# Rescheduling the tail of attention and the second PLE projection around the output projection, with small moves in the first GEMM pair and the layer-0 output loop

A Trainium2 kernel in raw Bass, reviewed for correctness before it was run.

## The reference

~~~python
import math
import jax, jax.numpy as jnp
from jax import lax
import numpy as np
D_MODEL = 2048
BATCH = 1
SEQ = 256
DEPTH = 2
PLE_DIM = 256
D_A = D_MODEL // 2
A_GROUPS = 8
CONV_A_WIDTH = 31
D_B = D_MODEL // 2
RG_HEADS = 8
RG_HEAD_DIM = D_B // RG_HEADS
CONV_B_WIDTH = 4
RG_C = 8.0
SB_HEADS = 16
SB_HEAD_DIM = D_MODEL // SB_HEADS
BLOCK_Q = 128
D_FF = 4 * D_MODEL
N_EVEN = (DEPTH + 1) // 2
N_ODD = DEPTH // 2
EPS = 1e-6
D_IN_REC = 2 * D_A + 2 * D_B
kernel_name = "hybrid_conformer_rglru_stickbreaking_trunk"
def rms_norm(x, g):
    xf = x.astype(jnp.float32)
    y = xf * lax.rsqrt(jnp.mean(xf * xf, axis=-1, keepdims=True) + EPS)
    return (y * g.astype(jnp.float32)).astype(x.dtype)
def layer_norm(x, g, b):
    xf = x.astype(jnp.float32)
    mu = jnp.mean(xf, axis=-1, keepdims=True)
    var = jnp.mean(jnp.square(xf - mu), axis=-1, keepdims=True)
    y = (xf - mu) * lax.rsqrt(var + EPS)
    return (y * g.astype(jnp.float32) + b.astype(jnp.float32)).astype(x.dtype)
def causal_depthwise_conv(x, w, b):
    k_width = w.shape[0]
    out = lax.conv_general_dilated(
        x, w[:, None, :].astype(x.dtype), window_strides=(1,), padding=[(k_width - 1, 0)],
        dimension_numbers=("NWC", "WIO", "NWC"), feature_group_count=x.shape[-1])
    return out + b
def rg_lru(x, w_a, b_a, w_x, b_x, lam):
    bsz, seq, ch = x.shape
    xh = x.reshape(bsz, seq, RG_HEADS, RG_HEAD_DIM)
    r = jax.nn.sigmoid(jnp.einsum("bshi,hij->bshj", xh, w_a).reshape(bsz, seq, ch) + b_a)
    i = jax.nn.sigmoid(jnp.einsum("bshi,hij->bshj", xh, w_x).reshape(bsz, seq, ch) + b_x)
    log_a = -RG_C * r.astype(jnp.float32) * jax.nn.softplus(-lam.astype(jnp.float32))
    a = jnp.exp(log_a)
    mult = jnp.sqrt(-jnp.expm1(2.0 * log_a))
    u = mult * (i * x).astype(jnp.float32)
    def combine(c1, c2):
        a1, u1 = c1
        a2, u2 = c2
        return a1 * a2, a2 * u1 + u2
    _, h = lax.associative_scan(combine, (a, u), axis=1)
    return h.astype(x.dtype)
def conv_recurrent_mixer(hn, w_in, conv_a_w, conv_a_b, ln_a_g, ln_a_b,
                         conv_b_w, conv_b_b, w_rg_a, b_rg_a, w_rg_x, b_rg_x, rg_lambda, w_out):
    u = hn @ w_in
    a_val, a_gate, xr, gr = jnp.split(u, [D_A, 2 * D_A, 2 * D_A + D_B], axis=-1)
    ya = a_val * jax.nn.sigmoid(a_gate)
    ya = causal_depthwise_conv(ya, conv_a_w, conv_a_b)
    ya = jax.nn.silu(layer_norm(ya, ln_a_g, ln_a_b))
    xr = causal_depthwise_conv(xr, conv_b_w, conv_b_b)
    yb = rg_lru(xr, w_rg_a, b_rg_a, w_rg_x, b_rg_x, rg_lambda) * jax.nn.gelu(gr)
    return jnp.concatenate([ya, yb], axis=-1) @ w_out
def stick_breaking_attention(q, k, v):
    bsz, nh, seq, dh = q.shape
    n_blocks = seq // BLOCK_Q
    scale = 1.0 / math.sqrt(dh)
    q_blocks = q.reshape(bsz, nh, n_blocks, BLOCK_Q, dh).transpose(2, 0, 1, 3, 4)
    key_pos = jnp.arange(seq)
    def one_block(args):
        q_blk, blk_idx = args
        z = jnp.einsum("bhqd,bhkd->bhqk", q_blk, k,
                       preferred_element_type=jnp.float32) * scale
        q_pos = blk_idx * BLOCK_Q + jnp.arange(BLOCK_Q)
        mask = key_pos[None, :] < q_pos[:, None]
        log_one_minus = jnp.where(mask, -jax.nn.softplus(z), 0.0)
        key_axis = log_one_minus.ndim - 1
        tail = lax.cumsum(log_one_minus, axis=key_axis, reverse=True) - log_one_minus
        log_w = jax.nn.log_sigmoid(z) + tail
        w = jnp.where(mask, jnp.exp(log_w), 0.0)
        return jnp.einsum("bhqk,bhkd->bhqd", w.astype(v.dtype), v)
    out = lax.map(one_block, (q_blocks, jnp.arange(n_blocks)))
    return out.transpose(1, 2, 0, 3, 4).reshape(bsz, nh, seq, dh)
def stick_breaking_mixer(hn, w_qkv, w_o):
    bsz, seq, _ = hn.shape
    qkv = hn @ w_qkv
    q, k, v = jnp.split(qkv, 3, axis=-1)
    to_heads = lambda t: t.reshape(bsz, seq, SB_HEADS, SB_HEAD_DIM).transpose(0, 2, 1, 3)
    o = stick_breaking_attention(to_heads(q), to_heads(k), to_heads(v))
    o = o.transpose(0, 2, 1, 3).reshape(bsz, seq, D_MODEL)
    return o @ w_o
def squared_relu_mlp(hn, w_up, w_down):
    return jnp.square(jax.nn.relu(hn @ w_up)) @ w_down
def setup_inputs(seed: int = 0) -> dict:
    key = jax.random.key(seed)
    ks = jax.random.split(key, 32)
    f32 = jnp.float32
    nrm = lambda k, shape, fan_in: jax.random.normal(k, shape, f32) * (fan_in ** -0.5)
    gain = lambda k, shape: 1.0 + 0.05 * jax.random.normal(k, shape, f32)
    small = lambda k, shape: 0.02 * jax.random.normal(k, shape, f32)
    a_c = jax.random.uniform(ks[16], (N_EVEN, D_B), f32, 0.9, 0.999)
    a0 = a_c ** (1.0 / RG_C)
    rg_lambda = jnp.log(a0) - jnp.log1p(-a0)
    return {
        "x": jax.random.normal(ks[0], (BATCH, SEQ, D_MODEL), f32),
        "p": jax.random.normal(ks[1], (DEPTH, BATCH, SEQ, PLE_DIM), f32),
        "norm_mix_g": gain(ks[2], (DEPTH, D_MODEL)),
        "norm_mlp_g": gain(ks[3], (DEPTH, D_MODEL)),
        "norm_ple_g": gain(ks[4], (DEPTH, D_MODEL)),
        "norm_f_g": gain(ks[5], (D_MODEL,)),
        "w_in_rec": nrm(ks[6], (N_EVEN, D_MODEL, D_IN_REC), D_MODEL),
        "conv_a_w": nrm(ks[7], (N_EVEN, CONV_A_WIDTH, D_A), CONV_A_WIDTH),
        "conv_a_b": small(ks[8], (N_EVEN, D_A)),
        "ln_a_g": gain(ks[9], (N_EVEN, D_A)),
        "ln_a_b": small(ks[10], (N_EVEN, D_A)),
        "conv_b_w": nrm(ks[11], (N_EVEN, CONV_B_WIDTH, D_B), CONV_B_WIDTH),
        "conv_b_b": small(ks[12], (N_EVEN, D_B)),
        "w_rg_a": nrm(ks[13], (N_EVEN, RG_HEADS, RG_HEAD_DIM, RG_HEAD_DIM), RG_HEAD_DIM),
        "b_rg_a": small(ks[14], (N_EVEN, D_B)),
        "w_rg_x": nrm(ks[15], (N_EVEN, RG_HEADS, RG_HEAD_DIM, RG_HEAD_DIM), RG_HEAD_DIM),
        "b_rg_x": small(ks[17], (N_EVEN, D_B)),
        "rg_lambda": rg_lambda,
        "w_out_rec": nrm(ks[18], (N_EVEN, D_A + D_B, D_MODEL), D_A + D_B),
        "w_qkv": nrm(ks[19], (N_ODD, D_MODEL, 3 * D_MODEL), D_MODEL),
        "w_o_attn": nrm(ks[20], (N_ODD, D_MODEL, D_MODEL), D_MODEL),
        "w_mlp_up": nrm(ks[21], (DEPTH, D_MODEL, D_FF), D_MODEL),
        "w_mlp_down": nrm(ks[22], (DEPTH, D_FF, D_MODEL), D_FF),
        "w_ple_proj": nrm(ks[23], (DEPTH, PLE_DIM, D_MODEL), PLE_DIM),
        "w_ple_gate": nrm(ks[24], (DEPTH, D_MODEL, D_MODEL), D_MODEL),
    }
def reference(x, p, norm_mix_g, norm_mlp_g, norm_ple_g, norm_f_g, w_in_rec, conv_a_w, conv_a_b,
              ln_a_g, ln_a_b, conv_b_w, conv_b_b, w_rg_a, b_rg_a, w_rg_x, b_rg_x, rg_lambda,
              w_out_rec, w_qkv, w_o_attn, w_mlp_up, w_mlp_down, w_ple_proj, w_ple_gate):
    h = x
    for i in range(DEPTH):
        j = i // 2
        hn = rms_norm(h, norm_mix_g[i])
        if i % 2 == 0:
            mix = conv_recurrent_mixer(hn, w_in_rec[j], conv_a_w[j], conv_a_b[j], ln_a_g[j], ln_a_b[j],
                                       conv_b_w[j], conv_b_b[j], w_rg_a[j], b_rg_a[j], w_rg_x[j],
                                       b_rg_x[j], rg_lambda[j], w_out_rec[j])
        else:
            mix = stick_breaking_mixer(hn, w_qkv[j], w_o_attn[j])
        h = h + mix
        h = h + squared_relu_mlp(rms_norm(h, norm_mlp_g[i]), w_mlp_up[i], w_mlp_down[i])
        gate = jax.nn.sigmoid(rms_norm(h, norm_ple_g[i]) @ w_ple_gate[i])
        h = h + (p[i] @ w_ple_proj[i]) * gate
    return rms_norm(h, norm_f_g)
_drawn_inputs = setup_inputs
def setup_inputs(seed=0):
    import zlib
    import numpy as np
    out = dict(_drawn_inputs(seed))
    spreads = {}
    factors = {'norm_ple_g': 7.326, 'conv_a_b': 3.157, 'ln_a_b': 6.832, 'b_rg_a': 52.824, 'b_rg_x': 29.04}
    for name, (base, spread) in spreads.items():
        noise = np.random.default_rng([zlib.crc32(name.encode()), seed]).standard_normal(out[name].shape)
        drawn = base * np.exp(spread * noise) if base else spread * noise
        out[name] = __import__('jax').numpy.asarray(drawn.astype(out[name].dtype))
    for name, factor in factors.items():
        out[name] = (out[name] * factor).astype(out[name].dtype)
    return out
~~~

## The kernel before

This version passed the check below.

Parts that the change does not touch are left out, as marked.

~~~python
from contextlib import ExitStack
import concourse.bass as bass
from concourse import mybir
P = 128
D = 2048
T = 256
FF = 4 * D
PLE = 256
DA = D // 2
DB = D // 2
CA = 31
CB = 4
DH = 128
NT = D // P
NG = D // T
CHUNK = 1024
NRAW = 4
NSPL = 8
EPS = 1e-6
PAD_A = CA - 1
PAD_B = CB - 1
XRP = PAD_B + T + 1
ALU = mybir.AluOpType
ACT = mybir.ActivationFunctionType
F32 = mybir.dt.float32
F32R = mybir.dt.float32r
AX_X = mybir.AxisListType.X
G_REC, C_REC = 0, 2
C_RG = 8
G_GLU, C_GLU = 8, 34
G_OUTB, C_OUTB = 16, 66
G_PLE0, C_PLE0 = 24, 82
G_OUTA, C_OUTA = 32, 87
G_MLP0, C_MLP0 = 40, 103
G_GATE0, C_GATE0 = 104, 359
G_QKV, C_QKV = 112, 391
# ... lines 37 to 40 left out
CHUNKS = 812
H_OUTB, H_OUTA, H_MLP0, H_GATE0, H_OUT1, H_MLP1, H_GATE1 = 0, 8, 16, 48, 56, 64, 96
NDG = 14
CA_PE = 24
CSTEPS = 39
LAM_STEPS = 17
GAIN = 0
CONV_A_W = GAIN + 7 * NT
CONV_A_B = CONV_A_W + 8 * CA
LN_G = CONV_A_B + 8
LN_B = LN_G + 8
CONV_B_W = LN_B + 8
CONV_B_B = CONV_B_W + 8 * CB
RG_BA = CONV_B_B + 8
RG_BX = RG_BA + 8
LAMBDA = RG_BX + 8
NPAR = LAMBDA + 8
def trunk(nc, xT, pT, par, w_in, w_rg_a, w_rg_x, w_out, w_qkv, w_o, w_up, w_down, w_proj, w_gate, outT):
    with ExitStack() as ctx:
        def sb(name, shape, dt=F32):
            return ctx.enter_context(nc.sbuf_tensor(name, shape, dt))
        def sem(name):
            return ctx.enter_context(nc.semaphore(name))
# ... lines 64 to 81 left out
        XA = sb("XA", [P, NT, 2, T], F32R)
        with nc.sbuf_tensor("glu", [P, 8, PAD_A + T], F32) as glu, \
                nc.sbuf_tensor("xrp", [P, 2, XRP], F32) as xrp, \
                nc.sbuf_tensor("rest", [P, 8 * 2 * T - 8 * (PAD_A + T) - 2 * XRP], F32), \
                nc.sbuf_tensor("rg", [P, 8, 2, T], F32) as rg:
            pass
        XB = sb("XB", [P, NT, 2, T], F32R)
        with nc.sbuf_tensor("qk0", [P, 2, 2, 2, T], F32R) as qk0, nc.sbuf_tensor("v0", [P, 2, 2, T], F32R) as v0, \
                nc.sbuf_tensor("te", [P, 2, 384], F32) as te:
            pass
        pp = sb("pp", [P, NT, T])
        with nc.sbuf_tensor("wrg", [P, 2, 4, 2, 256], F32R) as wrg:
            pass
        with nc.sbuf_tensor("mlt", [P, 8, T], F32) as mlt, nc.sbuf_tensor("dec", [P, 8, T], F32) as dec:
            pass
        with nc.sbuf_tensor("y", [P, 8, T], F32) as y, nc.sbuf_tensor("y2", [P, T], F32) as y2, \
                nc.sbuf_tensor("dg", [P, NDG, P], F32) as dg, nc.sbuf_tensor("ident", [P, P], F32) as ident:
# ... lines 99 to 104 left out
        ps = ctx.enter_context(nc.psum_tensor("ps", [P, 4, 512], F32))
        Z = ctx.enter_context(nc.psum_tensor("Z", [P, 2, 512], F32))
        O = ctx.enter_context(nc.psum_tensor("O", [P, 2, 512], F32))
# ... lines 108 to 193 left out
        def _(sp):
# ... lines 195 to 212 left out
            def mlp(layer, m):
                def up(f, i):
                    for s in range(2):
                        load_group(m + 4 * s, f * 8 + i, w_up[layer], f * D + i * 512 + 256 * s)
                def down(f):
                    with sp.Fori(0, 4) as i:
                        for s in range(2):
# ... lines 220 to 224 left out
                with sp.Fori(1, 4) as f:
                    with sp.Fori(0, 4) as i:
                        up(f, i)
                    down(f)
            def square(m, w):
                load_pair(m, w, (0, 256))
                with sp.Fori(1, 4) as i:
# ... lines 232 to 307 left out
        def _(pe):
            def chunk(b, m, it, x, kt0, first, last, tokens_out=False, releases=1):
                pe.wait_ge(lo_ready, it * 8 + (m + 1))
                w = spl[:, m % NSPL, :, :, :]
                for q in range(4):
                    kt, start, stop = kt0 + q, first and q == 0, last and q == 3
                    for o in range(2):
# ... lines 315 to 318 left out
                        else:
                            pe.matmul(ps[:, b + o, :], w[:, q, 0, c], x[:, kt, :, :], start=start, stop=False)
                            mm = pe.matmul(ps[:, b + o, 0:256], w[:, q, 1, c], x[:, kt, 0, :], start=False, stop=stop)
                mm.then_inc(chunk_used, releases)
            def gemm(g, gi, m, it, x, tiles=None, rows=(0, 4, 8, 12), tokens_out=False, mid=None):
                if counts(g - 1, gi):
                    pe.wait_ge(sum_ready, gi + (g - 1))
                for j, row in enumerate(rows):
                    if mid is not None and j == len(rows) // 2:
                        mid()
                    if tiles is not None:
                        pe.wait_ge(*tiles[j])
                    chunk(2 * (g % 2), m + j, it, x, row, j == 0, j == len(rows) - 1, tokens_out)
            def first_pair(g, m, x, tiles, stat=None, releases=1):
                for j in range(4):
                    pe.wait_ge(*tiles[j])
                    for s in range(2):
                        if j == 0 and g + s > 1:
                            pe.wait_ge(sum_ready, g + s - 1)
                        if j == 3 and s == 1 and stat is not None:
                            stat()
                        chunk(2 * s, m + 2 * j + s, 0, x, 4 * j, j == 0, j == 3,
                              releases=releases if j == 3 and s == 1 else 1)
            def stats(n, columns=False):
                pe.wait_ge(sq_folded, 16 * (n + 1))
                if n > 0:
                    pe.wait_ge(rstd_ready, n)
                mm = pe.matmul(Z[:, 0, 0:256], onesD[:, :], nacc[:, :], start=True, stop=True)
                if columns:
                    for t in range(2):
                        mm = pe.matmul(Z[:, 0, 256 + t:257 + t], nacc[:, t * P:(t + 1) * P], onesD[:, 0:1],
                                       start=False, stop=True, skip_group_check=True)
                mm.then_inc(stat_ready, 1)
            def after_res(f):
                return [(res_tiles, f + 2 * j + 2) for j in range(4)]
            def ple(g, m, layer, units):
                for u in units:
                    c, b = m + 1 + u // 2, 2 * (u % 2)
# ... lines 357 to 380 left out
            def suffix_sums(pr, i):
# ... lines 382 to 388 left out
                mm.then_inc(logw_ready, 1)
            def values(pr, i, s):
                v = vv[s]
                pe.wait_ge(qk_split, i * 6 + (3 * pr + 3))
                pe.wait_ge(w_split, i * 2 + (pr + 1))
                if counts(pr, i):
                    pe.wait_ge(att_tiles, i * 2 + pr)
                for e in range(2):
                    hc = slice(e * P, (e + 1) * P)
# ... lines 398 to 403 left out
            def mlp(g, m, x, hid, f_in, norm, u):
                first_pair(g, m, x, after_res(f_in), lambda: stats(norm))
                with pe.Fori(1, 4) as i:
                    for s in range(2):
# ... lines 408 to 411 left out
                             [(up_tiles, u + 2 * j + 2) for j in range(4)])
                with pe.Fori(1, 4) as f:
                    with pe.Fori(0, 4) as i:
                        for s in range(2):
                            gemm(g + s, f * 16 + i * 2, m + 4 * s, f * 8 + i, x)
                    with pe.Fori(0, 4) as i:
                        for s in range(2):
                            gemm(g + 8 + s, f * 16 + i * 2, m + 32 + 4 * s, f * 8 + i, hid,
                                 [(up_tiles, f * 8 + (u + 2 * j + 2)) for j in range(4)])
            def square(g, m, x, tiles):
                first_pair(g, m, x, tiles)
                with pe.Fori(1, 4) as i:
                    for s in range(2):
                        gemm(g + s, i * 2, m + 4 * s, i, x, tiles)
            def after_norm(g, m, x, f_in, norm):
                first_pair(g, m, x, after_res(f_in), lambda: stats(norm))
                with pe.Fori(1, 4) as i:
                    for s in range(2):
                        gemm(g + s, i * 2, m + 4 * s, i, x)
            pe.wait_ge(consts_ready, 1)
            first_pair(G_REC, 0, XA, after_res(0), lambda: stats(0), releases=3)
            def rg_head(pair, j):
                B = (Z, O)[j]
                if j == 0:
                    pe.wait_ge(xr_tiles, pair + 1)
                if pair > 0:
                    pe.wait_ge(rg_sum, 2 * pair + j - 1)
                for a in range(2):
                    x, w = XB[:, 8 + 2 * pair + j, :, :], wrg[:, a, pair, :, j * P:(j + 1) * P]
                    pe.matmul(B[:, a, :], w[:, 0, :], x, start=True, stop=False)
                    mm = pe.matmul(B[:, a, 0:256], w[:, 1, :], x[:, 0, :], start=False, stop=True)
                mm.then_inc(rg_done, 1)
            pe.wait_ge(lo_ready, C_RG + 2)
            for i in range(1, 4):
                for s in range(2):
                    gemm(G_REC + 2 * i + s, 0, C_REC + 8 * i + 4 * s, 0, XA)
                    rg_head(i - 1, s)
            rg_head(3, 0)
            rg_head(3, 1)
            def conv(pair, count, tap, n):
                if tap == 0:
                    pe.wait_ge(glu_ready, pair + 1)
                for k in range(tap, tap + n):
                    pe.wait_ge(dg_ready, count + (k + 1))
                    pe.matmul(O[:, 0, 0:256], dg[:, k % NDG, :], glu[:, bass.ds(pair * 2 + 1, 1), k:k + T],
                              start=(k == 0), stop=(k == CA_PE - 1), skip_group_check=True).then_inc(dg_used, 1)
            gemm(G_GLU, 0, C_GLU, 0, XA)
            pe.wait_ge(rg_sum, 8)
# ... lines 460 to 466 left out
            def ln_mean(n):
                pe.wait_ge(ln_part, n)
                pe.matmul(Z[:, 0, 0:256], onesA[:, :], nacc[:, :], start=True, stop=True).then_inc(ln_stat, 1)
            for s in range(NG):
                gemm(G_OUTB + s, 0, C_OUTB + 2 * s, 0, XB, [(yb_tiles, 1)] * 2, (8, 12),
# ... lines 472 to 475 left out
            with pe.Fori(0, 2) as i:
                for s in range(4):
                    gemm(G_OUTA + s, i * 4, C_OUTA + 2 * s, i, XB, [(ya_tiles, 1), (ya_tiles, 2)], (0, 4))
            mlp(G_MLP0, C_MLP0, XA, XB, 8, 1, 0)
            after_norm(G_GATE0, C_GATE0, XA, 16, 2)
            def pair(s, i, first):
                g, m = G_QKV + 3 * s, C_QKV + 12 * s
                if first:
                    first_pair(g, m, XB, after_res(24), lambda: stats(3, columns=True))
                else:
                    gemm(g, i * 6, m, i * 3, XB)
                    gemm(g + 1, i * 6, m + 4, i * 3, XB, mid=lambda: suffix_sums(s - 1, i))
                gemm(g + 2, i * 6, m + 8, i * 3, XB, tokens_out=True,
                     mid=None if first else lambda: values(s - 1, i, (s - 1) % 2))
                scores(s, i, s)
            pair(0, 0, True)
            pair(1, 0, False)
            with pe.Fori(1, 4) as i:
                pair(0, i, False)
                pair(1, i, False)
            ple(G_PLE1, C_PLE1, 1, range(4))
            suffix_sums(7, 0)
            ple(G_PLE1, C_PLE1, 1, range(4, 8))
            values(7, 0, 1)
            square(G_OUT1, C_OUT1, XA, [(att_tiles, 2 * j + 2) for j in range(4)])
            mlp(G_MLP1, C_MLP1, XB, XA, 32, 4, 32)
            after_norm(G_GATE1, C_GATE1, XB, 40, 5)
            stats(6)
        @block.scalar
        def _(act):
            def copy(out, in_, scale=1.0):
                return act.activation(out, in_, ACT.Copy, scale=scale)
            def split(m, it=0):
                if m < CHUNKS:
# ... lines 510 to 512 left out
                    copy(spl[:, m % NSPL, :, 0, :], raw[:, m % NRAW, :, :]).then_inc(hi_ready, 1)
            def period(m, it, k=4):
                for q in range(k):
                    split(m + NSPL + q, it)
            def split_rg(j):
                m = C_RG + j
                act.wait_ge(raw_landed[m % NRAW], 16 * (m // NRAW + 1))
                copy(wrg[:, j, :, 0, :], raw[:, m % NRAW, :, :]).then_inc(hi_ready, 1)
            def take_cross(g, gi, ready):
                if counts(g, gi):
                    act.wait_ge(sum_ready, gi + g)
                act.wait_ge(*ready)
                b = 2 * (g % 2)
                copy(cross[:, :, :], ps[:, b:b + 2, 256:512]).then_inc(cross_copied, 1)
            def group_done(m, it):
                return chunk_used, it * 8 + (m + 4)
            def group(g, gi, m, it, first=False, later=0):
                if not first:
                    period(m, it, 4 - later)
                    take_cross(g, gi, group_done(m, it))
                else:
                    s, m = g % 2, m - 4 * (g % 2)
                    for q in range(7 * s, 7 + s):
                        split(m + NSPL + q)
                    take_cross(g, 0, (chunk_used, m + 7 + s))
            def norm(n, columns=False):
                act.wait_ge(stat_ready, n + 1)
                r = act.activation(rB[:, :], Z[:, 0, 0:256], ACT.Sqrt, bias=epsb[:, :])
                if columns:
                    r = act.activation(rC[:, :], Z[:, 0, 256:258], ACT.Sqrt, bias=epsb[:, :])
                r.then_inc(root_ready, 1)
            def squares(t0):
                act.activation(tv[:, :, :], h[:, bass.ds(t0, 2), :], ACT.Square).then_inc(sq_ready, 1)
            def res_his(t0, n, X):
                for j in range(2):
                    r = act.activation(X[:, bass.ds(t0 + j, 1), 0, :], h[:, bass.ds(t0 + j, 1), :], ACT.Identity,
                                       scale=gain(n, t0 + j))
                r.then_inc(res_hi, 1)
            def residual(hidx, t0, n, X):
                act.wait_ge(res_ready, hidx + 1)
                squares(t0)
                if X is not None:
                    res_his(t0, n, X)
                else:
# ... lines 557 to 560 left out
                    r.then_inc(out_scaled, 1)
            def up(g, gi, m, it, u, t0, hid, norm_n=None, first=False):
                group(g, gi, m, it, first)
                if norm_n is not None:
                    norm(norm_n)
                act.wait_ge(up_relu, u + 1)
                act.activation(tv[:, :, :], tv[:, :, :], ACT.Square).then_inc(up_sq, 1)
                act.wait_ge(up_sq, u + 1)
                copy(hid[:, bass.ds(t0, 2), 0, :], tv[:, :, :]).then_inc(up_hi, 1)
            def gate(g, gi, m, it, k, hidx, t0, n, X, norm_n=None, first=False):
                group(g, gi, m, it, first, 2)
                if norm_n is not None:
                    norm(norm_n)
                if not first:
                    split(m + 2 + NSPL, it)
                act.wait_ge(gate_scaled, k + 1)
                act.activation(tv[:, :, :], tv[:, :, :], ACT.Sigmoid).then_inc(gate_sig, 1)
                if not first:
                    split(m + 3 + NSPL, it)
                residual(hidx, t0, n, X)
            def out_groups(g, m, hidx, n, X, first=False):
                if first:
                    for s in range(2):
                        group(g + s, 0, m + 4 * s, 0, True)
                        residual(hidx + s, 2 * s, n, X)
                with act.Fori(1 if first else 0, 4) as i:
                    for s in range(2):
                        group(g + s, i * 2, m + 4 * s, i, later=1)
                        split(m + 4 * s + 3 + NSPL, i)
                        residual(i * 2 + (hidx + s), i * 4 + 2 * s, n, X)
            def mlp(g, m, u, hidx, norm_in, hid, n, X):
                for s in range(2):
                    up(g + s, 0, m + 4 * s, 0, u + s, 2 * s, hid, norm_in if s == 0 else None, True)
                with act.Fori(1, 4) as i:
                    for s in range(2):
                        up(g + s, i * 2, m + 4 * s, i, i * 2 + (u + s), i * 4 + 2 * s, hid)
                with act.Fori(0, 4) as i:
                    for s in range(2):
                        group(g + 8 + s, i * 2, m + 32 + 4 * s, i)
                with act.Fori(1, 3) as f:
                    with act.Fori(0, 4) as i:
# ... lines 602 to 645 left out
            def round_x(c):
                act.wait_ge(xr_step, c * 9 + 9)
                copy(XB[:, bass.ds(c * 2 + 8, 2), 0, :], pp[:, bass.ds(c * 2, 2), :]).then_inc(xr_hi, 1)
            def gelu_gate(c):
                act.wait_ge(gr_scaled, c + 1)
# ... lines 651 to 731 left out
            def glu_pair(c):
                for q in range(8):
                    tap_matrices(c - 1, c * CA_PE - CA_PE, 3 * q, 3)
                    split(C_GLU + NSPL + q, c)
                    if isinstance(c, int) and q == 4:
                        act.wait_ge(rg_vec, 6)
                        copy(XB[:, 8:16, 0, :], pp[:, 0:8, :]).then_inc(rg_act, 1)
                    if q % 4 == 3:
                        take_cross(G_GLU + q // 4, c * 2, group_done(C_GLU + q - 3, c))
# ... lines 741 to 743 left out
            with act.Fori(2, 4) as c:
                glu_pair(c)
            def ple_cross(g, m, layer, units):
                for u in units:
                    take_cross(g + u, 0, (ple_done, 7 * layer + u + 1) if u < 7 else (chunk_used, m + 5))
            for s in range(NG):
# ... lines 750 to 756 left out
                if s == 5:
                    act.wait_ge(ln_vec, 1)
                    act.activation(dec[:, :, :], y[:, :, :], ACT.Square).then_inc(ln_act, 1)
            ple_cross(G_PLE0, C_PLE0, 0, (0,))
            for k in range(2):
                act.wait_ge(ln_vec, 3 + k)
                for t in range(4 * k, 4 * k + 4):
                    r = act.activation(y[:, t, :], y[:, t, :], ACT.Silu, scale=par_col(LN_G + t), bias=par_col(LN_B + t))
                    if t == 4 * k + 1:
                        ple_cross(G_PLE0, C_PLE0, 0, (1 + 3 * k,))
                r.then_inc(ln_act, 1)
                ple_cross(G_PLE0, C_PLE0, 0, (2 + 3 * k,))
                act.wait_ge(ln_act, 3 + 2 * k)
                copy(XB[:, 4 * k:4 * k + 4, 0, :], y[:, 4 * k:4 * k + 4, :]).then_inc(ln_act, 1)
                ple_cross(G_PLE0, C_PLE0, 0, (3 + 3 * k,))
            ple_cross(G_PLE0, C_PLE0, 0, (7,))
            period(C_PLE0, 0, 5)
            with act.Fori(0, 2) as i:
                for s in range(4):
                    m = C_OUTA + 2 * s
                    take_cross(G_OUTA + s, i * 4, (chunk_used, i * 8 + (m + 2)))
                    split(m + NSPL, i)
                    act.wait_ge(res_ready, i * 4 + (H_OUTA + s + 1))
                    squares(i * 8 + 2 * s)
                    split(m + NSPL + 1, i)
                    res_his(i * 8 + 2 * s, 1, XA)
            mlp(G_MLP0, C_MLP0, 0, H_MLP0, 1, XB, 2, XA)
            gates(G_GATE0, C_GATE0, 0, H_GATE0, 2, 3, XB)
            def soft_exp(pr, i):
                act.wait_ge(z_ready, i * 2 + (pr + 1))
                act.activation(te[:, :, :], Z[:, :, 0:384], ACT.Abs).then_inc(z_abs, 1)
                act.wait_ge(z_abs, i * 2 + (pr + 1))
                act.activation(te[:, :, :], te[:, :, :], ACT.Exp, scale=-1.0).then_inc(z_exp, 1)
                act.wait_ge(z_exp, i * 2 + (pr + 1))
                act.activation(te[:, :, :], te[:, :, :], ACT.Ln, bias=1.0).then_inc(z_log, 1)
            def soft_round(pr, i):
                act.wait_ge(soft_ready, i * 2 + (pr + 1))
                copy(ws[:, :, 0, :], tl[:, :, :]).then_inc(soft_hi, 1)
            def weights_exp(pr, i):
                act.wait_ge(logw_cut, i * 2 + (pr + 1))
                act.activation(tl[:, :, :], te[:, :, :], ACT.Exp).then_inc(w_exp, 1)
            def weights_round(pr, i):
                act.wait_ge(w_ready, i * 2 + (pr + 1))
                copy(ws[:, :, 0, :], tl[:, :, :]).then_inc(w_hi, 1)
            def out_round(pr, i):
                act.wait_ge(o_ready, i * 2 + (pr + 1))
                copy(XA[:, bass.ds(i * 4 + 2 * pr, 2), 0, :], O[:, :, 0:256]).then_inc(o_hi, 1)
            def qkv(part, s, i, first=False):
                g, m = G_QKV + 3 * s + part, C_QKV + 12 * s + 4 * part
# ... lines 806 to 809 left out
                else:
                    for q in range(4):
                        if steps[q] is not None and not first:
                            steps[q](s - 1, i)
                        split(m + NSPL + q, i * 3)
                if not (first and part < 2):
                    take_cross(g, i * 6, group_done(m, i * 3))
                if first and part == 0:
                    norm(3, columns=True)
                act.wait_ge(qk_scaled, i * 6 + (3 * s + part + 1))
                out = vv[s][:, :, 0, :] if part == 2 else qk[s][:, part, :, 0, :]
                copy(out, tv[:, :, :]).then_inc(qk_hi, 1)
            for s in range(2):
                for part in range(3):
                    qkv(part, s, 0, first=(s == 0))
            with act.Fori(1, 4) as i:
                for s in range(2):
                    for part in range(3):
                        qkv(part, s, i)
            soft_exp(7, 0)
            ple_cross(G_PLE1, C_PLE1, 1, range(2))
            soft_round(7, 0)
            ple_cross(G_PLE1, C_PLE1, 1, range(2, 4))
            weights_exp(7, 0)
            ple_cross(G_PLE1, C_PLE1, 1, range(4, 6))
            weights_round(7, 0)
            ple_cross(G_PLE1, C_PLE1, 1, range(6, 8))
            period(C_PLE1, 0, 5)
            out_round(7, 0)
            out_groups(G_OUT1, C_OUT1, H_OUT1, 4, XB, True)
            mlp(G_MLP1, C_MLP1, 32, H_MLP1, 4, XA, 5, XB)
            gates(G_GATE1, C_GATE1, 8, H_GATE1, 5, 6, None)
            norm(6)
        @block.vector
        def _(dve):
            def split(m, it=0):
                if m < CHUNKS:
                    dve.wait_ge(hi_ready, it * 8 + (m + 1))
                    s = spl[:, m % NSPL, :, :, :]
                    dve.tensor_tensor(s[:, :, 1, :], raw[:, m % NRAW, :, :], s[:, :, 0, :].bitcast(F32),
                                      ALU.subtract).then_inc(lo_ready, 1)
            def split_rg(j):
                m = C_RG + j
                dve.wait_ge(hi_ready, m + 1)
                s = wrg[:, j, :, :, :]
                dve.tensor_tensor(s[:, :, 1, :], raw[:, m % NRAW, :, :], s[:, :, 0, :].bitcast(F32),
                                  ALU.subtract).then_inc(lo_ready, 1)
            def period(m, it, k=4):
                for q in range(k):
                    split(m + NSPL + q, it)
            def group(g, gi, m, it, first=False, later=0):
                if not first:
                    period(m, it, 4 - later)
                else:
                    s = g % 2
                    for q in range(7 * s, 7 + s):
                        split(m - 4 * s + NSPL + q)
                take_sum(g, gi)
            def lo_of(X, t0, n, v):
                return dve.tensor_tensor(X[:, bass.ds(t0, n), 1, :], v, X[:, bass.ds(t0, n), 0, :].bitcast(F32),
                                         ALU.subtract)
            def take_sum(g, gi, out=None):
                b = 2 * (g % 2)
                dve.wait_ge(cross_copied, gi + (g + 1))
                dve.tensor_tensor(tv[:, :, :] if out is None else out, cross[:, :, :], ps[:, b:b + 2, 0:256],
                                  ALU.add).then_inc(sum_ready, 1)
            def scaled(g, gi, out, done):
                dve.wait_ge(sum_ready, gi + (g + 1))
                dve.tensor_tensor(out, tv[:, :, :], bcast(rB[:, :], 2), ALU.mult).then_inc(done, 1)
            def norm(n, columns=False):
# ... lines 880 to 885 left out
            def clear(n):
# ... lines 887 to 889 left out
                dve.wait_ge(nacc_clear, n + 1)
            def fold(f):
                dve.wait_ge(sq_ready, f + 1)
                dve.tensor_tensor(tv[:, 0, :], tv[:, 0, :], tv[:, 1, :], ALU.add).then_inc(sq_folded, 1)
                dve.wait_ge(sq_folded, f * 2 + 1)
                dve.tensor_tensor(nacc[:, :], nacc[:, :], tv[:, 0, :], ALU.add).then_inc(sq_folded, 1)
                dve.wait_ge(sq_folded, f * 2 + 2)
            def res_los(f, t0, n, X):
                dve.wait_ge(res_hi, f + 1)
                for j in range(2):
# ... lines 900 to 903 left out
            def add_h(hidx, t0, first=False):
                if not first:
                    dve.wait_ge(res_ready, hidx - 7)
                ht = h[:, bass.ds(t0, 2), :]
                dve.tensor_tensor(ht, ht, tv[:, :, :], ALU.add).then_inc(res_ready, 1)
                dve.wait_ge(res_ready, hidx + 1)
            def residual(f, t0, n, X):
                fold(f)
                if X is not None:
                    res_los(f, t0, n, X)
            def up(g, gi, m, it, u, t0, hid, norm_n=None, first=False):
                group(g, gi, m, it, first)
                if norm_n is not None:
                    norm(norm_n)
                dve.wait_ge(sum_ready, gi + (g + 1))
                dve.scalar_tensor_tensor(out=tv[:, :, :], in0=tv[:, :, :], scalar=0.0, in1=bcast(rB[:, :], 2),
                                         op0=ALU.max, op1=ALU.mult).then_inc(up_relu, 1)
                dve.wait_ge(up_hi, u + 1)
                lo_of(hid, t0, 2, tv[:, :, :]).then_inc(up_tiles, 1)
                dve.wait_ge(up_tiles, u + 1)
            def down(g, gi, m, it, hidx, t0, first=False, later=0):
                group(g, gi, m, it, first, later)
                dve.wait_ge(sum_ready, gi + (g + 1))
                add_h(hidx, t0)
            def gate(g, gi, m, it, k, f, hidx, t0, n, X, norm_n=None, first=False):
                group(g, gi, m, it, first, 2)
                if norm_n is not None:
                    norm(norm_n)
                    clear(n)
                scaled(g, gi, tv[:, :, :], gate_scaled)
                if not first:
                    split(m + 2 + NSPL, it)
                dve.wait_ge(gate_sig, k + 1)
                dve.tensor_tensor(tv[:, :, :], tv[:, :, :], pp[:, bass.ds(t0, 2), :], ALU.mult).then_inc(gate_mul, 1)
                dve.wait_ge(gate_mul, k + 1)
                add_h(hidx, t0)
                if not first:
                    split(m + 3 + NSPL, it)
                residual(f, t0, n, X)
            def out_groups(g, m, hidx, f, n, X, first=False):
                clear(n)
                if first:
                    for s in range(2):
                        down(g + s, 0, m + 4 * s, 0, hidx + s, 2 * s, True)
                        residual(f + s, 2 * s, n, X)
                with dve.Fori(1 if first else 0, 4) as i:
                    for s in range(2):
                        down(g + s, i * 2, m + 4 * s, i, i * 2 + (hidx + s), i * 4 + 2 * s, later=1)
                        split(m + 4 * s + 3 + NSPL, i)
                        residual(i * 2 + (f + s), i * 4 + 2 * s, n, X)
            def mlp(g, m, u, hidx, norm_in, hid, f_out, n, X):
                for s in range(2):
                    up(g + s, 0, m + 4 * s, 0, u + s, 2 * s, hid, norm_in if s == 0 else None, True)
                with dve.Fori(1, 4) as i:
                    for s in range(2):
                        up(g + s, i * 2, m + 4 * s, i, i * 2 + (u + s), i * 4 + 2 * s, hid)
                with dve.Fori(0, 4) as i:
                    for s in range(2):
                        down(g + 8 + s, i * 2, m + 32 + 4 * s, i, i * 2 + (hidx + s), i * 4 + 2 * s)
                with dve.Fori(1, 3) as f:
                    with dve.Fori(0, 4) as i:
# ... lines 965 to 988 left out
            def link(ins):
                steps[0] += 1
                ins.then_inc(lam_chain, 1)
                dve.wait_ge(lam_chain, steps[0])
            dve.wait_ge(par_landed, 16)
            dve.wait_ge(consts_ready, 2)
# ... lines 995 to 1030 left out
            def x_rest(c):
                dve.wait_ge(xr_hi, c + 1)
                lo_of(XB, c * 2 + 8, 2, pp[:, bass.ds(c * 2, 2), :]).then_inc(xr_tiles, 1)
            def gate_value(c):
                take_sum(G_REC + 1, c * 2)
# ... lines 1036 to 1152 left out
            def glu_pair(c):
                for q in range(8):
# ... lines 1155 to 1161 left out
                    if isinstance(c, int) and q == 6:
                        dve.wait_ge(rg_act, 8)
                        lo_of(XB, 8, 8, pp[:, 0:8, :]).then_inc(yb_tiles, 1)
                glu_gate(c, lambda: conv_end(c - 1))
            glu_pair(1)
            with dve.Fori(2, 4) as c:
                glu_pair(c)
            def ple_sums(g, units):
                for u in units:
                    take_sum(g + u, 0, pp[:, 2 * u:2 * u + 2, :])
# ... lines 1172 to 1195 left out
            for k in range(2):
                yk = y[:, 4 * k:4 * k + 4, :]
                dve.tensor_tensor(yk, yk, bcast(nacc[:, :], 4), ALU.mult).then_inc(ln_vec, 1)
                ple_sums(G_PLE0, (k,))
            ple_sums(G_PLE0, (2,))
            for k in range(2):
                dve.wait_ge(ln_act, 4 + 2 * k)
                lo_of(XB, 4 * k, 4, y[:, 4 * k:4 * k + 4, :]).then_inc(ya_tiles, 1)
                ple_sums(G_PLE0, range(3, 6) if k == 0 else range(6, 8))
            period(C_PLE0, 0, 5)
            dve.wait_ge(ln_vec, 4)
            clear(1)
            with dve.Fori(0, 2) as i:
                for s in range(4):
                    take_sum(G_OUTA + s, i * 4)
                    dve.wait_ge(sum_ready, i * 4 + (G_OUTA + s + 1))
                    add_h(i * 4 + (H_OUTA + s), i * 8 + 2 * s)
                    split(C_OUTA + 2 * s + NSPL, i)
                    fold(i * 4 + (8 + s))
                    split(C_OUTA + 2 * s + 1 + NSPL, i)
                    res_los(i * 4 + (8 + s), i * 8 + 2 * s, 1, XA)
            mlp(G_MLP0, C_MLP0, 0, H_MLP0, 1, XB, 16, 2, XA)
            gates(G_GATE0, C_GATE0, 0, 24, H_GATE0, 2, 3, XB)
            z = Z[:, :, 0:384]
            def keep_earlier_keys(done):
                d = tl[:, :, :].rearrange("p e (b n) -> p e b n", n=P)[:, :, 0:3:2, :]
                dve.tensor_tensor(d, d, mask[:, :].unsqueeze(1).unsqueeze(1).broadcast_to([P, 2, 2, P]),
                                  ALU.mult).then_inc(done, 1)
            def soft_sum(pr, i):
                dve.wait_ge(z_log, i * 2 + (pr + 1))
# ... lines 1226 to 1229 left out
            def soft_rest(pr, i):
                dve.wait_ge(soft_hi, i * 2 + (pr + 1))
                dve.tensor_tensor(ws[:, :, 1, :], tl[:, :, :], ws[:, :, 0, :].bitcast(F32),
                                  ALU.subtract).then_inc(soft_split, 1)
            def weights_cut(pr, i):
                dve.wait_ge(logw_ready, i * 2 + (pr + 1))
                dve.tensor_scalar(te[:, :, :], z, 0.0, None, ALU.min).then_inc(logw_cut, 1)
            def weights_mask(pr, i):
                dve.wait_ge(w_exp, i * 2 + (pr + 1))
                keep_earlier_keys(w_ready)
            def weights_rest(pr, i):
                dve.wait_ge(w_hi, i * 2 + (pr + 1))
                dve.tensor_tensor(ws[:, :, 1, :], tl[:, :, :], ws[:, :, 0, :].bitcast(F32),
                                  ALU.subtract).then_inc(w_split, 1)
            def out_rest(pr, i):
                dve.wait_ge(o_hi, i * 2 + (pr + 1))
                lo_of(XA, i * 4 + 2 * pr, 2, O[:, :, 0:256]).then_inc(att_tiles, 1)
            def qkv(part, s, i, first=False):
                g, m = G_QKV + 3 * s + part, C_QKV + 12 * s + 4 * part
# ... lines 1249 to 1273 left out
                X = vv[s] if part == 2 else qk[s][:, part, :, :, :]
                lo_of(X, 0, 2, tv[:, :, :]).then_inc(qk_split, 1)
                dve.wait_ge(qk_split, i * 6 + (3 * s + part + 1))
            for s in range(2):
                for part in range(3):
                    qkv(part, s, 0, first=(s == 0))
            with dve.Fori(1, 4) as i:
                for s in range(2):
                    for part in range(3):
                        qkv(part, s, i)
            ple_sums(G_PLE1, range(2))
            soft_sum(7, 0)
            soft_rest(7, 0)
            ple_sums(G_PLE1, range(2, 4))
            weights_cut(7, 0)
            ple_sums(G_PLE1, range(4, 6))
            weights_mask(7, 0)
            weights_rest(7, 0)
            ple_sums(G_PLE1, range(6, 8))
            period(C_PLE1, 0, 5)
            out_rest(7, 0)
            out_groups(G_OUT1, C_OUT1, H_OUT1, 32, 4, XB, True)
            mlp(G_MLP1, C_MLP1, 32, H_MLP1, 4, XA, 40, 5, XB)
            gates(G_GATE1, C_GATE1, 8, 48, H_GATE1, 5, 6, None)
            norm(6)
            dve.wait_ge(out_scaled, 8)
            for q in range(4):
                hq = h[:, 4 * q:4 * q + 4, :]
                dve.tensor_tensor(hq, hq, bcast(rB[:, :], 4), ALU.mult).then_inc(out_ready, 1)
def _columns(a, n):
    import numpy as np
    return np.asarray(a).reshape(-1, n, P).transpose(2, 0, 1).reshape(P, -1)
def kernel(x, p, norm_mix_g, norm_mlp_g, norm_ple_g, norm_f_g, w_in_rec, conv_a_w, conv_a_b, ln_a_g, ln_a_b,
# ... lines 1307 to 1323 left out
    aps = {k: nc.dram_tensor(f"in_{k}", v.shape, mybir.dt.from_np(v.dtype), kind="ExternalInput").ap()
           for k, v in ins.items()}
    out = nc.dram_tensor("outT", (D, T), F32, kind="ExternalOutput").ap()
# ... lines 1327 to 1330 left out
~~~

## The change

The change keeps the tensor engine fed while the last head pair of stick-breaking attention finishes. All eight PLE units of layer 1 now run back to back before the last suffix sums. The last pair's weight steps and value product are folded into the first GEMM pair of the output projection, through a `mid` hook on the PE and `steps` tables keyed by chunk on ACT and DVE. The first statistics matmul also moves behind its whole GEMM pair, and the layer-0 output loop issues its weight splits earlier.

~~~diff
--- before.py
+++ after.py
@@ -328,10 +328,12 @@
                         mid()
                     if tiles is not None:
                         pe.wait_ge(*tiles[j])
                     chunk(2 * (g % 2), m + j, it, x, row, j == 0, j == len(rows) - 1, tokens_out)
-            def first_pair(g, m, x, tiles, stat=None, releases=1):
+            def first_pair(g, m, x, tiles, stat=None, releases=1, mid=None):
                 for j in range(4):
+                    if j == 2 and mid is not None:
+                        mid()
                     pe.wait_ge(*tiles[j])
                     for s in range(2):
                         if j == 0 and g + s > 1:
                             pe.wait_ge(sum_ready, g + s - 1)
@@ -417,10 +419,10 @@
                     with pe.Fori(0, 4) as i:
                         for s in range(2):
                             gemm(g + 8 + s, f * 16 + i * 2, m + 32 + 4 * s, f * 8 + i, hid,
                                  [(up_tiles, f * 8 + (u + 2 * j + 2)) for j in range(4)])
-            def square(g, m, x, tiles):
-                first_pair(g, m, x, tiles)
+            def square(g, m, x, tiles, mid):
+                first_pair(g, m, x, tiles, mid=mid)
                 with pe.Fori(1, 4) as i:
                     for s in range(2):
                         gemm(g + s, i * 2, m + 4 * s, i, x, tiles)
             def after_norm(g, m, x, f_in, norm):
@@ -428,9 +430,10 @@
                 with pe.Fori(1, 4) as i:
                     for s in range(2):
                         gemm(g + s, i * 2, m + 4 * s, i, x)
             pe.wait_ge(consts_ready, 1)
-            first_pair(G_REC, 0, XA, after_res(0), lambda: stats(0), releases=3)
+            first_pair(G_REC, 0, XA, after_res(0), releases=3)
+            stats(0)
             def rg_head(pair, j):
                 B = (Z, O)[j]
                 if j == 0:
                     pe.wait_ge(xr_tiles, pair + 1)
@@ -492,13 +495,11 @@
             pair(1, 0, False)
             with pe.Fori(1, 4) as i:
                 pair(0, i, False)
                 pair(1, i, False)
-            ple(G_PLE1, C_PLE1, 1, range(4))
+            ple(G_PLE1, C_PLE1, 1, range(8))
             suffix_sums(7, 0)
-            ple(G_PLE1, C_PLE1, 1, range(4, 8))
-            values(7, 0, 1)
-            square(G_OUT1, C_OUT1, XA, [(att_tiles, 2 * j + 2) for j in range(4)])
+            square(G_OUT1, C_OUT1, XA, [(att_tiles, 2 * j + 2) for j in range(4)], lambda: values(7, 0, 1))
             mlp(G_MLP1, C_MLP1, XB, XA, 32, 4, 32)
             after_norm(G_GATE1, C_GATE1, XB, 40, 5)
             stats(6)
         @block.scalar
@@ -525,15 +526,17 @@
                 b = 2 * (g % 2)
                 copy(cross[:, :, :], ps[:, b:b + 2, 256:512]).then_inc(cross_copied, 1)
             def group_done(m, it):
                 return chunk_used, it * 8 + (m + 4)
-            def group(g, gi, m, it, first=False, later=0):
+            def group(g, gi, m, it, first=False, later=0, steps={}):
                 if not first:
                     period(m, it, 4 - later)
                     take_cross(g, gi, group_done(m, it))
                 else:
                     s, m = g % 2, m - 4 * (g % 2)
                     for q in range(7 * s, 7 + s):
+                        if q in steps:
+                            steps[q]()
                         split(m + NSPL + q)
                     take_cross(g, 0, (chunk_used, m + 7 + s))
             def norm(n, columns=False):
                 act.wait_ge(stat_ready, n + 1)
@@ -577,12 +580,12 @@
                 act.activation(tv[:, :, :], tv[:, :, :], ACT.Sigmoid).then_inc(gate_sig, 1)
                 if not first:
                     split(m + 3 + NSPL, it)
                 residual(hidx, t0, n, X)
-            def out_groups(g, m, hidx, n, X, first=False):
+            def out_groups(g, m, hidx, n, X, first=None):
                 if first:
                     for s in range(2):
-                        group(g + s, 0, m + 4 * s, 0, True)
+                        group(g + s, 0, m + 4 * s, 0, True, steps=first)
                         residual(hidx + s, 2 * s, n, X)
                 with act.Fori(1 if first else 0, 4) as i:
                     for s in range(2):
                         group(g + s, i * 2, m + 4 * s, i, later=1)
@@ -774,13 +777,10 @@
             with act.Fori(0, 2) as i:
                 for s in range(4):
                     m = C_OUTA + 2 * s
                     take_cross(G_OUTA + s, i * 4, (chunk_used, i * 8 + (m + 2)))
-                    split(m + NSPL, i)
-                    act.wait_ge(res_ready, i * 4 + (H_OUTA + s + 1))
-                    squares(i * 8 + 2 * s)
-                    split(m + NSPL + 1, i)
-                    res_his(i * 8 + 2 * s, 1, XA)
+                    period(m, i, 2)
+                    residual(i * 4 + (H_OUTA + s), i * 8 + 2 * s, 1, XA)
             mlp(G_MLP0, C_MLP0, 0, H_MLP0, 1, XB, 2, XA)
             gates(G_GATE0, C_GATE0, 0, H_GATE0, 2, 3, XB)
             def soft_exp(pr, i):
                 act.wait_ge(z_ready, i * 2 + (pr + 1))
@@ -826,18 +826,14 @@
                 for s in range(2):
                     for part in range(3):
                         qkv(part, s, i)
             soft_exp(7, 0)
-            ple_cross(G_PLE1, C_PLE1, 1, range(2))
+            ple_cross(G_PLE1, C_PLE1, 1, range(3))
             soft_round(7, 0)
-            ple_cross(G_PLE1, C_PLE1, 1, range(2, 4))
-            weights_exp(7, 0)
-            ple_cross(G_PLE1, C_PLE1, 1, range(4, 6))
-            weights_round(7, 0)
-            ple_cross(G_PLE1, C_PLE1, 1, range(6, 8))
+            ple_cross(G_PLE1, C_PLE1, 1, range(3, 8))
             period(C_PLE1, 0, 5)
-            out_round(7, 0)
-            out_groups(G_OUT1, C_OUT1, H_OUT1, 4, XB, True)
+            out_groups(G_OUT1, C_OUT1, H_OUT1, 4, XB, {
+                0: lambda: weights_exp(7, 0), 1: lambda: weights_round(7, 0), 4: lambda: out_round(7, 0)})
             mlp(G_MLP1, C_MLP1, 32, H_MLP1, 4, XA, 5, XB)
             gates(G_GATE1, C_GATE1, 8, H_GATE1, 5, 6, None)
             norm(6)
         @block.vector
@@ -856,14 +852,16 @@
                                   ALU.subtract).then_inc(lo_ready, 1)
             def period(m, it, k=4):
                 for q in range(k):
                     split(m + NSPL + q, it)
-            def group(g, gi, m, it, first=False, later=0):
+            def group(g, gi, m, it, first=False, later=0, steps={}):
                 if not first:
                     period(m, it, 4 - later)
                 else:
                     s = g % 2
                     for q in range(7 * s, 7 + s):
+                        if q in steps:
+                            steps[q]()
                         split(m - 4 * s + NSPL + q)
                 take_sum(g, gi)
             def lo_of(X, t0, n, v):
                 return dve.tensor_tensor(X[:, bass.ds(t0, n), 1, :], v, X[:, bass.ds(t0, n), 0, :].bitcast(F32),
@@ -920,10 +918,10 @@
                                          op0=ALU.max, op1=ALU.mult).then_inc(up_relu, 1)
                 dve.wait_ge(up_hi, u + 1)
                 lo_of(hid, t0, 2, tv[:, :, :]).then_inc(up_tiles, 1)
                 dve.wait_ge(up_tiles, u + 1)
-            def down(g, gi, m, it, hidx, t0, first=False, later=0):
-                group(g, gi, m, it, first, later)
+            def down(g, gi, m, it, hidx, t0, first=False, later=0, steps={}):
+                group(g, gi, m, it, first, later, steps)
                 dve.wait_ge(sum_ready, gi + (g + 1))
                 add_h(hidx, t0)
             def gate(g, gi, m, it, k, f, hidx, t0, n, X, norm_n=None, first=False):
                 group(g, gi, m, it, first, 2)
@@ -939,13 +937,13 @@
                 add_h(hidx, t0)
                 if not first:
                     split(m + 3 + NSPL, it)
                 residual(f, t0, n, X)
-            def out_groups(g, m, hidx, f, n, X, first=False):
+            def out_groups(g, m, hidx, f, n, X, first=None):
                 clear(n)
                 if first:
                     for s in range(2):
-                        down(g + s, 0, m + 4 * s, 0, hidx + s, 2 * s, True)
+                        down(g + s, 0, m + 4 * s, 0, hidx + s, 2 * s, True, steps=first)
                         residual(f + s, 2 * s, n, X)
                 with dve.Fori(1 if first else 0, 4) as i:
                     for s in range(2):
                         down(g + s, i * 2, m + 4 * s, i, i * 2 + (hidx + s), i * 4 + 2 * s, later=1)
@@ -1207,14 +1205,13 @@
             clear(1)
             with dve.Fori(0, 2) as i:
                 for s in range(4):
                     take_sum(G_OUTA + s, i * 4)
+                    split(C_OUTA + 2 * s + NSPL, i)
                     dve.wait_ge(sum_ready, i * 4 + (G_OUTA + s + 1))
                     add_h(i * 4 + (H_OUTA + s), i * 8 + 2 * s)
-                    split(C_OUTA + 2 * s + NSPL, i)
-                    fold(i * 4 + (8 + s))
                     split(C_OUTA + 2 * s + 1 + NSPL, i)
-                    res_los(i * 4 + (8 + s), i * 8 + 2 * s, 1, XA)
+                    residual(i * 4 + (8 + s), i * 8 + 2 * s, 1, XA)
             mlp(G_MLP0, C_MLP0, 0, H_MLP0, 1, XB, 16, 2, XA)
             gates(G_GATE0, C_GATE0, 0, 24, H_GATE0, 2, 3, XB)
             z = Z[:, :, 0:384]
             def keep_earlier_keys(done):
@@ -1280,20 +1277,16 @@
             with dve.Fori(1, 4) as i:
                 for s in range(2):
                     for part in range(3):
                         qkv(part, s, i)
-            ple_sums(G_PLE1, range(2))
+            ple_sums(G_PLE1, range(3))
             soft_sum(7, 0)
             soft_rest(7, 0)
-            ple_sums(G_PLE1, range(2, 4))
-            weights_cut(7, 0)
-            ple_sums(G_PLE1, range(4, 6))
-            weights_mask(7, 0)
-            weights_rest(7, 0)
-            ple_sums(G_PLE1, range(6, 8))
+            ple_sums(G_PLE1, range(3, 8))
             period(C_PLE1, 0, 5)
-            out_rest(7, 0)
-            out_groups(G_OUT1, C_OUT1, H_OUT1, 32, 4, XB, True)
+            out_groups(G_OUT1, C_OUT1, H_OUT1, 32, 4, XB, {
+                0: lambda: (weights_cut(7, 0), weights_mask(7, 0)), 1: lambda: weights_rest(7, 0),
+                4: lambda: out_rest(7, 0)})
             mlp(G_MLP1, C_MLP1, 32, H_MLP1, 4, XA, 40, 5, XB)
             gates(G_GATE1, C_GATE1, 8, 48, H_GATE1, 5, 6, None)
             norm(6)
             dve.wait_ge(out_scaled, 8)
~~~

## The check

The check is the build for the chip, then a run in the instruction-level simulator with its race detector on. The run must end, and the outputs must be finite and agree with the reference within bounds. The ways it can end:

A. it passes
B. a data race: two accesses to the same memory (SBUF, PSUM or DRAM) that nothing orders, a PSUM bank conflict among them
C. a semaphore race: a wait that different increments can meet, or an increment or clear that is not ordered with a wait and can change what the wait sees
D. deadlock or hang: instructions wait on each other for ever, whether the build finds the cycle, the simulator stops, or the run times out
E. NaN or inf turns up in an output or on the way
F. wrong values: finite, but they differ from the reference by more than the check allows
G. a read of memory that was never written or still holds another tile's data, or an access out of bounds
H. the build refuses the kernel: no space, an operand or instruction that the hardware rules do not allow, or a check of the builder such as low-precision accumulation
I. the chip stops the program with an error

## The review, before the run

**Semaphores in the new tail (C_OUT1 = m)**
- `period(C_PLE1, 0, 5)` splits up to chunk m+7 before `out_groups`, so PE chunks m to m+3 need only `att_tiles` 2 and 4 and the last two PLE sums. All are available.
- At q=0, DVE `weights_cut` needs `logw_ready` 8, which PE signals before `square`. ACT `weights_exp` follows it, then `weights_mask`.
- At q=1, `weights_round` and `weights_rest` give `w_split` 8. Reaching them needs only chunk m used.
- PE `values` runs at j == 2, after chunks m to m+3, and gives `o_ready` 8.
- At q=4, ACT and DVE have waited only for chunks up to m+3. `out_rest` then raises `att_tiles` to 8, which j=3 needs. j=2 needs only 6. No cycle.
- The odd group visits only q=7, which is not a key, so each step runs once.

**PLE units 0 to 7 in one run.** PE needs the sum two units back. DVE pauses after unit 2 for `soft_sum` and `soft_rest`, which depend only on ACT steps already queued. No cycle.

**PSUM.** `values` writes O while groups are open in `ps`, in different banks, so it does not clear their accumulation bits. Z is rewritten by `stats(4)` only after later folds, which follow `weights_cut` on DVE.

**`stats(0)` after the pair.** It now also follows chunk 7, which fits the eight initial `spl` slots. The startup code is not shown, but a norm ahead of split 7 is unlikely.

**Layer-0 OUTA loop.** `period(m, i, 2)` needs chunks m and m+1, both covered by the `take_cross` wait. `squares` still waits for `res_ready`, and DVE's first split precedes `add_h` without waiting on it. Safe.

**Shared SBUF: the place that deserves the least trust.** `qk0`, `v0` and `te` are allocated in a `with` that ends in `pass`, then `pp = sb("pp", [P, NT, T])` takes the same bytes.
- `qk0` is 2·2·2·256 = 2048 words and `v0` is 1024.
- `te` therefore spans words 3072 to 3839 of `pp`, which are tiles 12, 13 and 14.
- `ple_sums` puts unit u in `pp[:, 2*u:2*u+2, :]`, so units 6 and 7 land on `te`.

The old order respected this. `weights_cut` wrote `te`, `weights_mask` waited on `w_exp` (so ACT had read `te`), and only then came `ple_sums(G_PLE1, range(6, 8))`.

The new order is `ple_sums(G_PLE1, range(3, 8))`, `period`, then `weights_cut(7, 0)` inside `out_groups`. That step runs `dve.tensor_scalar(te[:, :, :], z, 0.0, None, ALU.min)`. It overwrites finished PLE products in tiles 12 to 14 with capped log weights.

Attention itself stays correct, because `weights_exp` reads the fresh `te`. Much later, `gate` multiplies the sigmoid by `pp[:, bass.ds(t0, 2), :]`. For three of the sixteen channel tiles it uses log weights, some tens or more below zero, instead of values near unit size. The final norm then spreads the error to all channels through its mean square.

**Would the race detector stop it first?** Unit 6's sum is ordered through ACT's cross copy for unit 7. Unit 7's write and `weights_cut` are on the same engine, and `clear(n)` ends in `dve.wait_ge(nacc_clear, n + 1)` between them. If that clear is a DVE instruction, its wait covers the earlier DVE writes. The code relies on in-order completion elsewhere too: `res_his` increments only on its last activation. The read in `gate` is ordered behind many waits. The overwrite is therefore ordered, finite and silent.

**NaN and uninitialised reads.** `te` holds min(z, 0) of written PSUM, so it is finite.

Chances: A 4, B 6, C 1, D 3, E 1, F 83, G 1, H 1, I 0.

Forecast: F

## The result

The version read memory that it had not written, or went out of bounds.

~~~text
RuntimeError: Attempt to read data for sbuf tensor pp (id: 33) accessed memory that's potentially conflicting with
  - te (line 90, 
~~~

## The repair

A later version passed the same check. Against the failing version:

~~~diff
--- before.py
+++ after.py
@@ -788,19 +788,19 @@
                 act.wait_ge(z_abs, i * 2 + (pr + 1))
                 act.activation(te[:, :, :], te[:, :, :], ACT.Exp, scale=-1.0).then_inc(z_exp, 1)
                 act.wait_ge(z_exp, i * 2 + (pr + 1))
                 act.activation(te[:, :, :], te[:, :, :], ACT.Ln, bias=1.0).then_inc(z_log, 1)
             def soft_round(pr, i):
                 act.wait_ge(soft_ready, i * 2 + (pr + 1))
                 copy(ws[:, :, 0, :], tl[:, :, :]).then_inc(soft_hi, 1)
             def weights_exp(pr, i):
                 act.wait_ge(logw_cut, i * 2 + (pr + 1))
-                act.activation(tl[:, :, :], te[:, :, :], ACT.Exp).then_inc(w_exp, 1)
+                act.activation(tl[:, :, :], tl[:, :, :], ACT.Exp).then_inc(w_exp, 1)
             def weights_round(pr, i):
                 act.wait_ge(w_ready, i * 2 + (pr + 1))
                 copy(ws[:, :, 0, :], tl[:, :, :]).then_inc(w_hi, 1)
             def out_round(pr, i):
                 act.wait_ge(o_ready, i * 2 + (pr + 1))
                 copy(XA[:, bass.ds(i * 4 + 2 * pr, 2), 0, :], O[:, :, 0:256]).then_inc(o_hi, 1)
             def qkv(part, s, i, first=False):
                 g, m = G_QKV + 3 * s + part, C_QKV + 12 * s + 4 * part
                 steps = ((soft_exp, soft_round, None, None), (None, None, weights_exp, weights_round),
@@ -1224,19 +1224,19 @@
                                          op0=ALU.max, op1=ALU.add).then_inc(soft_raw, 1)
                 dve.wait_ge(soft_raw, i * 2 + (pr + 1))
                 keep_earlier_keys(soft_ready)
             def soft_rest(pr, i):
                 dve.wait_ge(soft_hi, i * 2 + (pr + 1))
                 dve.tensor_tensor(ws[:, :, 1, :], tl[:, :, :], ws[:, :, 0, :].bitcast(F32),
                                   ALU.subtract).then_inc(soft_split, 1)
             def weights_cut(pr, i):
                 dve.wait_ge(logw_ready, i * 2 + (pr + 1))
-                dve.tensor_scalar(te[:, :, :], z, 0.0, None, ALU.min).then_inc(logw_cut, 1)
+                dve.tensor_scalar(tl[:, :, :], z, 0.0, None, ALU.min).then_inc(logw_cut, 1)
             def weights_mask(pr, i):
                 dve.wait_ge(w_exp, i * 2 + (pr + 1))
                 keep_earlier_keys(w_ready)
             def weights_rest(pr, i):
                 dve.wait_ge(w_hi, i * 2 + (pr + 1))
                 dve.tensor_tensor(ws[:, :, 1, :], tl[:, :, :], ws[:, :, 0, :].bitcast(F32),
                                   ALU.subtract).then_inc(w_split, 1)
             def out_rest(pr, i):
                 dve.wait_ge(o_hi, i * 2 + (pr + 1))
~~~

## Which parts matter

Each of these was run through the same check:

- only the part of the repair at lines 797 to 797 (from `act.activation(tl[:, :, :], te[:, :, :], ACT.Exp).then_inc(w_exp, 1)`) of the failing version: read memory that it had not written, or went out of bounds, as before
- only the part of the repair at lines 1233 to 1233 (from `dve.tensor_scalar(te[:, :, :], z, 0.0, None, ALU.min).then_inc(logw_cu`) of the failing version: read memory that it had not written, or went out of bounds ("RuntimeError: Attempt to read data for sbuf tensor te (id: 32) accessed memory that's potentially conflicting with /   - pp (line 61, ")

## Why

**The fault.** The memory of `pp` is shared. `qk0`, `v0` and `te` are allocated in a `with` whose body is `pass`. The next line that takes space is `pp = sb("pp", [P, NT, T])`.

Per partition, `qk0` holds 2·2·2·256 = 2048 words and `v0` holds 2·2·256 = 1024. `te` holds 2·384 = 768, which is words 3072 to 3839. With 256 words to a tile of `pp`, those are tiles 12, 13 and 14. `ple_sums` writes unit u to `pp[:, 2 * u:2 * u + 2, :]`, so unit 6 fills tiles 12 and 13 and unit 7 fills tiles 14 and 15.

**The order before the change.** DVE ran `weights_cut(7, 0)`, which writes `te`. It then ran `weights_mask(7, 0)`, which waits on `w_exp`, so ACT had already read `te`. Only after `weights_rest(7, 0)` came `ple_sums(G_PLE1, range(6, 8))`. Units 6 and 7 were the last writers of those bytes.

**The order after it.** DVE runs `ple_sums(G_PLE1, range(3, 8))` and `period(C_PLE1, 0, 5)`, then enters `out_groups`. There the entry for key 0 calls `weights_cut(7, 0)`. Its line `dve.tensor_scalar(te[:, :, :], z, 0.0, None, ALU.min)` writes over the finished PLE products of tiles 12 to 14.

The bytes now belong to `te`. The next printed reader of `pp` is the layer-1 `gate`, with `pp[:, bass.ds(t0, 2), :]`. When it reaches those tiles, the simulator refuses the read of `pp` because the memory conflicts with `te`.

**The repair.** `weights_cut` now writes `tl`, and `weights_exp` reads `tl` and writes it in place. Nothing printed then touches `te` after `soft_exp(7, 0)` and the soft sum, both of which come before units 6 and 7 are written. `tl` is free by then, because `soft_rest(7, 0)` has finished with it and waited on `soft_hi` for ACT's rounding. This is a cure: the PLE products are no longer overwritten. It keeps the new schedule, and the repaired version passed.

**The runs of parts.** Both lines are needed.
- With only the `weights_exp` line, `weights_cut` still overwrites `pp`, and the failure is as before.
- With only the `weights_cut` line, `pp` is safe. `weights_exp` still reads `te`, and for the last pair those bytes now belong to units 6 and 7. The message turns round: a read of `te` conflicts with `pp`.

**Lines with nothing to do with it.** The move of `stats(0)`, the `mid` hook in `first_pair`, the reordered `OUTA` loop and the `steps` tables as a mechanism all remain in the version that passed. Moving `weights_cut(7, 0)` and `weights_mask(7, 0)`, which waits on `w_exp`, back before units 6 and 7 on DVE, with ACT and PE reordered to match, should also work (not run).

**What is not settled.** The message is cut off and does not print the instruction or the bytes. The bodies of `gates` are left out, so the loop trip of the refused read is not shown. That `te` starts at word 3072 follows from the allocation order; the message confirms only that the two tensors overlap.

## On a chip

Yes, it would do harm: `weights_cut` would replace PLE products in SBUF with capped log weights, and `gate` would add them to `h` after multiplying by the sigmoid, giving wrong outputs. In the printed code nothing would make the chip raise an error for this. This rests on the allocation and the instruction order in the code; no chip run is shown.

## The review in hindsight

The review found the cause exactly: the overlay, the words 3072 to 3839, tiles 12 to 14, and the new order of `ple_sums(G_PLE1, range(3, 8))` before `weights_cut(7, 0)`. It then chose F and gave G a chance of 1.

The step that went wrong is the word "silent" in "The overwrite is therefore ordered, finite and silent." At that step the review asked only whether the race detector would object. It assumed that a properly ordered write through one tensor, read back through another, passes unnoticed until the outputs are compared.

Under "NaN and uninitialised reads" it checked only that `te` is finite and comes from written PSUM, and did not ask who owned the bytes when `pp` was read. Its own trace held the answer: the last write to those bytes goes by the name `te` and the next read by the name `pp`. That is a read of memory holding another tensor's data, which this simulator refuses at the read, before any comparison.

## What to carry to other kernels

When work is moved earlier or later in a kernel that overlays tensors by hand, list the byte range of each overlaid name and check that the last write before every read used the same name. Correct semaphores do not protect such memory, because an ordered overwrite is still an overwrite. The simulator stops at the first Vector engine read whose SBUF bytes belong to another tensor, as at `gate`'s read of `pp` here, so there this fault appears as a refused read and not as wrong values. If a buffer is moved to end an overlap, move its writer and its reader together: each half alone failed here.
